# A change to a kernel

A Trainium2 kernel in raw Bass. Each change is traced through the code before it is run; then its result is given, and at the end why.

## The inputs

From the reference program:

~~~python
D_MODEL = 1024
BATCH = 1
SEQ = 512
DEPTH = 2
N_A_LAYERS = DEPTH // 2
N_B_LAYERS = DEPTH - N_A_LAYERS
MLSTM_HEADS = 8
MLSTM_QK_DIM = D_MODEL // 2 // MLSTM_HEADS
MLSTM_V_DIM = D_MODEL // MLSTM_HEADS
MLSTM_CHUNK = 64
MLSTM_SPLITS = [MLSTM_HEADS * MLSTM_QK_DIM, MLSTM_HEADS * MLSTM_QK_DIM, MLSTM_HEADS * MLSTM_V_DIM,
                MLSTM_HEADS * MLSTM_V_DIM, MLSTM_HEADS, MLSTM_HEADS]
MLSTM_IN = sum(MLSTM_SPLITS)
FOX_HEADS = 16
FOX_HEAD_DIM = D_MODEL // FOX_HEADS
FOX_BLOCK = 128
D_FF = 2816
CONV_WIDTH = 3
EPS = 1e-6
GRID_W = 64
CTX_LEN = 256
CHUNK = 128
A_GROUPS = 4
A_W = D_MODEL // 2
A_GROUP_DIM = A_W // A_GROUPS
B_HEAD_DIM = 64
B_W = D_MODEL // 2
B_HEADS = B_W // B_HEAD_DIM
WIN_H = 8
WIN_W = 16
MIX_IN = 2 * A_W + 3 * B_W
MIX_OUT = A_W + B_W
CONV_K = 31
CONV_W = D_MODEL
FFN = 4 * D_MODEL
N_EVEN = (DEPTH + 1) // 2
N_ODD = DEPTH // 2
NEG = -1e30
_drawn_inputs = setup_inputs
def setup_inputs(seed=0):
    out = dict(first_inputs(seed))
    for name, value in second_inputs(seed + 1).items():
        if name != "x":
            out[name + "_2"] = value
    return out
def setup_inputs(seed=0):
    import zlib
    import numpy as np
    out = dict(_drawn_inputs(seed))
    spreads = {}
    factors = {'ctx_2': 7.063,
     'c_ctx_2': 3.069,
     'norm_g_2': 3.366,
     'ln_v_g_2': 8.0,
     'b_sp_2': 7.914,
     'rpb_2': 64.0,
     'b_pw1_2': 35.934,
     'b_dw_2': 26.412,
     'ln_c_g_2': 41.724,
     'ln_c_b_2': 64.0,
     'b_pw2_2': 64.0}
    for name, (base, spread) in spreads.items():
        noise = np.random.default_rng([zlib.crc32(name.encode()), seed]).standard_normal(out[name].shape)
        drawn = base * np.exp(spread * noise) if base else spread * noise
        out[name] = __import__('jax').numpy.asarray(drawn.astype(out[name].dtype))
    for name, factor in factors.items():
        out[name] = (out[name] * factor).astype(out[name].dtype)
    return out
~~~

## The kernel

This version passes the check below. Parts that the changes do not touch are left out, as marked.

~~~python
from contextlib import ExitStack
import concourse.bass as bass
from concourse import mybir
ALU = mybir.AluOpType
ACT = mybir.ActivationFunctionType
AX = mybir.AxisListType
F32 = mybir.dt.float32
F32R = mybir.dt.float32r
P = 128
T = 512
TB = T // P
D = 1024
DT = D // P
# ... lines 14 to 27 left out
def ds(a, n):
    return bass.ds(a, n)
VECTORS = [
    ("norm_mix_pre", 16), ("norm_mix_post", 16), ("norm_ffn_pre", 16), ("norm_ffn_post", 16),
# ... lines 32 to 35 left out
ROW = {}
# ... lines 37 to 41 left out
VBLOCKS = -(-VROWS // P)
# ... lines 43 to 53 left out
def linear_plan():
    stages = [("m_q", 2, 8), ("m_k", 2, 8), ("m_v", 4, 8), ("m_o", 4, 8), ("m_out", 4, 8)]
    def ffn1(layer):
        for part, n in enumerate((8, 8, 6)):
            stages.append((f"f{layer}_up{part}", n, 8))
            stages.append((f"f{layer}_down{part}", 4, n))
    def ffn2(layer):
        for part in range(4):
            stages.append((f"s{layer}_up{part}", 4, 8))
            stages.append((f"s{layer}_down{part}", 4, 8))
    ffn1(0)
    stages.extend([("kv_v", 4, 8), ("kv_k", 4, 8), ("x_q", 4, 8), ("x_g", 4, 8), ("x_out", 4, 8)])
    ffn1(1)
# ... lines 67 to 74 left out
        c += 2 * n
        g += n
    return plan, c
FILLS = ["pre0", "mlstm", "ffn0", "kv", "pre1", "fox", "ffn1", "ctx", "even", "mix", "mlp0", "odd", "conf", "mlp1"]
FILL = {name: 8 * i for i, name in enumerate(FILLS)}
NORMS = ["pre0", "post0", "ffn0", "fpost0", "kv", "post1", "ffn1", "fpost1", "ctx", "even", "mlp0",
# ... lines 81 to 87 stand in the diff
    with ExitStack() as ctx:
        arena = ctx.enter_context(nc.sbuf_tensor("arena", [P, 212736 // 4], F32))
        origin = 16512
        def at(name, offset, shape, dt=F32):
            return nc.alloc_sbuf_tensor_at(name, shape, dt, offset=origin + offset)
        def sem(name):
            return ctx.enter_context(nc.semaphore(name))
        K = 1024
        X = at("X", 0, [P, DT, T])
        Y = at("Y", 16 * K, [P, DT, T])
        H_hi = at("H_hi", 32 * K, [P, DT, T], F32R)
        H_lo = at("H_lo", 48 * K, [P, DT, T], F32R)
# ... lines 100 to 102 left out
        hid_hi = at("hid_hi", 112 * K, [P, DT, T], F32R)
        hid_lo = at("hid_lo", 128 * K, [P, DT, T], F32R)
# ... lines 105 to 107 left out
        VT = at("VT", 184 * K, [P, VBLOCKS * P])
        S = at("S", 188 * K, [P, 4, T])
        SQ = at("SQ", 196 * K, [P, 2, T])
        Dg = at("Dg", 200 * K, [P, TB, P])
        root = Dg[:].rearrange("p b n -> p (b n)")
# ... lines 113 to 125 left out
        gates_T = small("gates_T", [P, 3, TB, 8])
        c_T = small("c_T", [P, TB, 16])
# ... lines 128 to 146 left out
        x_tm = at("x_tm", 16 * K, [P, TB, D])
        v_rows = at("v_rows", 112 * K, [P, VBLOCKS, P])
        gw_raw = at("gw_raw", 16 * K, [P, DT, P])
        gw_hi = at("gw_hi", 20 * K, [P, DT, P], F32R)
        gw_lo = at("gw_lo", 24 * K, [P, DT, P], F32R)
        mQ = at("mQ", 112 * K, [P, 4, T])
        mK = at("mK", 120 * K, [P, 4, T])
        mV = at("mV", 128 * K, [P, TB, D])
        xK = at("xK", 112 * K, [P, DT, T])
        xV = at("xV", 128 * K, [P, TB, D])
        xQ = at("xQ", 144 * K, [P, DT, T])
# ... lines 158 to 166 left out
        xPT0 = at("xPT0", 160 * K, [P, TB, T])
        xPT1 = at("xPT1", 168 * K, [P, TB, T])
        ctx_tm = at("ctx_tm", 16 * K, [P, 2, D])
        ct = at("ct", 24 * K, [P, DT, CTX])
        g_tm = at("g_tm", 24 * K, [P, TB, 512])
        nK = at("nK", 112 * K, [P, 4, T])
        nV = at("nV", 120 * K, [P, TB, 512])
# ... lines 174 to 184 left out
        G = ctx.enter_context(nc.psum_tensor("G", [P, 4, 512], F32))
# ... lines 186 to 189 left out
        chunk_used = sem("chunk_used")
        pair_read = [sem(f"pair_read{p}") for p in range(2)]
        h_ready = sem("h_ready")
        h_hi = sem("h_hi")
        h_lo = sem("h_lo")
        n_sq = sem("n_sq")
        n_ss = sem("n_ss")
        n_sd = sem("n_sd")
        n_row = sem("n_row")
        r_t = sem("r_t")
        x_ready = sem("x_ready")
# ... lines 201 to 216 left out
        g_zero = sem("g_zero")
        g_hi = sem("g_hi")
        g_lo = sem("g_lo")
        g_mm = sem("g_mm")
        f_a = sem("f_a")
# ... lines 222 to 227 stand in the diff
        row_d = sem("row_d")
        row_t = sem("row_t")
        row_c = sem("row_c")
        ml = {k: sem(f"ml_{k}") for k in ("stg", "dg", "bc", "n0", "n1", "s", "e", "p", "num", "sq", "ss", "st",
                                          "y", "nar")}
# ... lines 233 to 239 left out
        TOKENS = [(hid_l, 1), (tb_mm, 2), (tb_e, 4), (cv_pe, 2), (cv_d, 2), (ml["p"], 4)]
# ... lines 241 to 246 left out
        vt = lambda name, t: VT[:, ROW[name] + t:ROW[name] + t + 1]
        def read_of(name, g):
            return (plan[name]["group"] + g) // 2 + 1
        def wait_read(eng, name, g):
            eng.wait_ge(pair_read[g % 2], read_of(name, g))
# ... lines 252 to 255 left out
        used_after = lambda name: 4 + 2 * (plan[name]["group"] + plan[name]["groups"])
        ident4 = ident[:].unsqueeze(1).to_broadcast([P, TB, P])
        def h_ready_wait(eng, name, t):
            eng.wait_ge(h_ready, READY[name] + t + 1)
        def fill_act(act, name, ready, shift, after, n=T, after_upper=None):
            if after:
                act.wait_ge(chunk_used, after)
            for t in range(DT):
                if t == KC and after_upper:
                    act.wait_ge(chunk_used, after_upper)
                h_ready_wait(act, name, t)
                if shift:
                    ins = act.activation(H_hi[:, t, 0:n], S[:, t % 4, 0:n], ACT.Identity, bias=shift(t))
                else:
                    ins = act.activation(H_hi[:, t, 0:n], S[:, t % 4, 0:n], ACT.Copy)
                ins.then_inc(h_hi, 1)
        def fill_dve(dve, name, produce, shift, after, n=T, after_upper=None):
            def low(t):
                if t == KC and after_upper:
                    dve.wait_ge(chunk_used, after_upper)
                dve.wait_ge(h_hi, FILL[name] + t + 1)
                if shift:
                    ins = dve.scalar_tensor_tensor(H_lo[:, t, 0:n], S[:, t % 4, 0:n], shift(t), H_hi[:, t, 0:n],
                                                   ALU.add, ALU.subtract)
                else:
                    ins = dve.tensor_tensor(H_lo[:, t, 0:n], S[:, t % 4, 0:n], H_hi[:, t, 0:n], ALU.subtract)
                ins.then_inc(h_lo, 1)
            if after:
                dve.wait_ge(chunk_used, after)
            for t in range(DT):
                if FILL[name] + t - 3 > 0:
                    dve.wait_ge(h_lo, FILL[name] + t - 3)
                produce(t, S[:, t % 4, 0:n]).then_inc(h_ready, 1)
# ... lines 289 to 291 left out
        def split_act(act, name, ready, src):
            for t in range(DT):
                ready(t)
                act.activation(H_hi[:, t, :], src[:, t, :], ACT.Copy).then_inc(h_hi, 1)
        def split_dve(dve, name, src):
            for t in range(DT):
                dve.wait_ge(h_hi, FILL[name] + t + 1)
                dve.tensor_tensor(H_lo[:, t, :], src[:, t, :], H_hi[:, t, :], ALU.subtract).then_inc(h_lo, 1)
        def squares_act(act, name, src, stage):
            st = plan[stage]
            first = 8 * NORM[name]
            def evacuate(i, p, g):
                wait_read(act, stage, g)
                for m in range(2):
                    if first + m - 1 > 0:
                        act.wait_ge(n_ss, g * 2 + (first + m - 1))
                        act.activation(tok[:, 44 + m:45 + m], eps[:, 0:1], ACT.Copy)
                    act.activation(SQ[:, m:m + 1, :], src[:, ds(g * 2 + m, 1), :], ACT.Square).then_inc(n_sq, 1)
            return evacuate
        def norm_act(act, name, src, ready, blocks=TB):
            i, n = NORM[name], blocks * P
            for t in range(DT if src is not None else 0):
                ready(t)
                if 8 * i + t - 1 > 0:
                    act.wait_ge(n_ss, 8 * i + t - 1)
                act.activation(SQ[:, t % 2, 0:n], src[:, t, 0:n], ACT.Square).then_inc(n_sq, 1)
            act.wait_ge(n_ss, 8 * i + 8)
# ... lines 319 to 324 stand in the diff
        def pre_dve(dve, name, src, gain, shift, after, blocks=TB):
            row = norm_dve(dve, name, blocks)
# ... lines 327 to 333 stand in the diff
                dve.wait_ge(r_t, b - 8 + t + 1)
                dve.tensor_tensor(X[:, t, :], X[:, t, :], S[:, t % 4, :], ALU.add).then_inc(x_ready, 1)
            for t in range(DT):
                if t >= 4:
                    dve.wait_ge(x_ready, b + t - 3)
# ... lines 339 to 345 stand in the diff
            act.activation(w_hi[:, j, :], raw[:, j, :], ACT.Copy).then_inc(hi_done, 1)
        def split_lo(dve, chunk, i, j):
            dve.wait_ge(hi_done, i * 4 + (chunk + j + 1))
            dve.tensor_tensor(w_lo[:, j, :], raw[:, j, :], w_hi[:, j, :], ALU.subtract).then_inc(lo_done, 1)
        def groups(eng, name, split, evacuate):
            st = plan[name]
            def body(i, more):
                for p in range(2):
# ... lines 354 to 356 left out
                    if evacuate:
                        eng.wait_ge(chunk_used, i * 4 + (2 * st["group"] + 2 * p + 6))
# ... lines 359 to 364 left out
        def gate_weights_act(act, n):
            act.wait_ge(g_dma, 32 if n == 0 else 48)
            act.activation(gw_hi[:], gw_raw[:], ACT.Copy).then_inc(g_hi, 1)
        def gate_weights_dve(dve, n):
            dve.wait_ge(g_hi, n + 1)
            dve.tensor_tensor(gw_lo[:], gw_raw[:], gw_hi[:], ALU.subtract).then_inc(g_lo, 1)
        def ffn1_act(act, layer):
            base = HIDDEN[f"f{layer}"]
            cw = ROW["ffn_conv_w"] + 132 * layer
            cb = ROW["ffn_conv_b"] + 44 * layer
            for part in range(3):
                def up(i, p, g):
                    u = g + (base + 8 * part)
# ... lines 378 to 386 stand in the diff
                groups(act, f"f{layer}_up{part}", split_hi, up)
                if part == 2:
                    act.preload_act_table_set(LN_EXP)
                def down(i, p, g):
                    act.activation(two(Y, g), G[:, 2 * p:2 * p + 2, :], ACT.Copy).then_inc(pair_read[p], 1)
                groups(act, f"f{layer}_down{part}", split_hi,
                       (down, None, squares_act(act, f"fpost{layer}", Y, f"f{layer}_down2"))[part])
        def ffn1_dve(dve, link, layer):
            base = HIDDEN[f"f{layer}"]
            cw = ROW["ffn_conv_w"] + 132 * layer
            for part in range(3):
                def up(i, p, g):
                    u = g + (base + 8 * part)
# ... lines 400 to 416 stand in the diff
                    dve.tensor_tensor(hid_lo[:, ds(g, 1), :], S[:, 3:4, :], hid_hi[:, ds(g, 1), :],
                                      ALU.subtract).then_inc(hid_l, 1)
                groups(dve, f"f{layer}_up{part}", split_lo, up)
                def down(i, p, g):
                    y = two(Y, g)
                    wait_read(dve, f"f{layer}_down{part - 1}", g)
                    dve.tensor_tensor(y, G[:, 2 * p:2 * p + 2, :], y, ALU.add).then_inc(pair_read[p], 1)
                groups(dve, f"f{layer}_down{part}", split_lo, down if part else None)
        w_mod, MCH = a["w_mod_2"], 256
        def pool_mod(pool):
            pool.wait_ge(cs_ready, 1)
            pool.tensor_tensor(cs[:], cs[:], VT[:, ROW["c_2"]:ROW["c_2"] + 16], ALU.mult).then_inc(pool_c, 1)
# ... lines 429 to 431 left out
            def load(layer, half, first, g):
                src = w_mod[layer].rearrange("(k p) n -> p k n", p=P)[:, 4 * half:4 * half + 4,
                                                                      ds(g * MCH + first, MCH)]
                pool.dma_start(mod_w[:, half], src).then_inc(mod_landed[half], 16)
            def run(layer, vec, count, acc):
                for half in range(2):
                    load(layer, half, 0, 0)
                def body(i, more):
# ... lines 440 to 442 left out
                    for half in range(2):
# ... lines 444 to 447 left out
                        step(pool.tensor_tensor(w[:, 0:2], w[:, 0:2], w[:, 2:4], ALU.add), 3 * half + 2)
                        dst = mod_t[:] if half == 0 else w[:, 0]
                        step(pool.tensor_tensor(dst, w[:, 0], w[:, 1], ALU.add), 3 * half + 3)
                        if more and half == 0:
                            load(layer, 0, MCH, i)
                    step(pool.tensor_tensor(acc[:, ds(i * MCH, MCH)], mod_t[:], mod_w[:, 1, 0], ALU.add), 7)
# ... lines 454 to 463 left out
            pool.wait_ge(chunk_used, used_after("f1_up2"))
# ... lines 465 to 472 left out
            pool.wait_ge(x_ready, RESIDS["fpost1"] + 8)
            pool.dma_start(ctx_tm[:], a["ctx_2"].rearrange("a (b p) d -> p (a b) d", p=P)).then_inc(ctx_dma, 16)
            pool.wait_ge(h_lo, FILL["even"] + 8)
            pool.dma_start(S[:, 0, :].rearrange("p (g q) -> p g q", g=4),
# ... lines 477 to 480 left out
        def mod_columns(pe, layer, first, end):
            if first == 0:
                pe.wait_ge(mod_done, layer + 1)
            for j in range(first, end):
# ... lines 485 to 489 left out
        def mod_first(dve, link, layer):
# ... lines 491 to 494 left out
            if layer == 0:
                link(dve.tensor_tensor(cmod[:], M[:, 3, 48:64], VT[:, b:b + 16], ALU.add))
                link(dve.scalar_tensor_tensor(cgain[:], cmod[:, 8:16], 1.0, VT[:, gr:gr + 8], ALU.add, ALU.mult))
            link(dve.tensor_tensor(mod[:, 0:16], M[:, 3, 0:16], VT[:, b:b + 16], ALU.add))
            dve.scalar_tensor_tensor(gain1[:], mod[:, 8:16], 1.0, VT[:, gr:gr + 8], ALU.add,
                                     ALU.mult).then_inc(mod_ok, 1)
        def mod_rest(dve, link, layer):
# ... lines 502 to 506 left out
            link(dve.tensor_tensor(mod[:, 16:48], M[:, 3, 16:48], VT[:, b + 16:b + 48], ALU.add))
            if layer == 1:
                link(dve.tensor_tensor(gb[:], mod[:, 16:24], VT[:, ROW["b_pw2_2"]:ROW["b_pw2_2"] + 8], ALU.mult))
# ... lines 510 to 554 left out
        def mlstm_act(act):
            act.wait_ge(g_mm, 1)
            act.wait_ge(chunk_used, used_after("m_o"))
            act.wait_ge(h_lo, FILL["pre0"] + 8)
            act.activation(rows[0:8, 0, :], M[0:8, 2, :], ACT.Identity, bias=b_m[:, 0:1]).then_inc(row_a, 1)
            act.activation(rows[0:8, 1, :], M[32:40, 2, :], ACT.Copy).then_inc(row_a, 1)
# ... lines 561 to 563 left out
            act.activation(rows[0:8, 9, :], rows[0:8, 2, :], ACT.Ln, bias=1.0).then_inc(row_a, 1)
            act.wait_ge(row_c, 1)
            act.activation(rows[0:8, 10, :], rows[0:8, 7, :], ACT.Exp, scale=-1.0).then_inc(row_c, 1)
            for i in range(0, 4):
                for e in range(2):
# ... lines 569 to 571 left out
                    act.activation(N0, M[:, 1, :], ACT.Copy, scale=-1.0).then_inc(ml["n0"], 1)
                    act.wait_ge(ml["n0"], h + 2)
                    act.wait_ge(ml["n1"], h + 2)
                    for s in range(TB):
                        act.wait_ge(ml["p"], h * 4 + (s + 3))
                        bias = gates_T[:, 0, s, ds(h, 1)]
# ... lines 578 to 583 left out
                    act.activation(SQ[:, 0, :], M[:, 2, :], ACT.Square).then_inc(ml["sq"], 1)
            act.wait_ge(ml["nar"], 1)
            act.activation(n3[:], n3[:], ACT.Sqrt, bias=eps[:], scale=1.0 / P).then_inc(ml["nar"], 1)
            fill_act(act, "mlstm", None, None, None)
        def mlstm_dve(dve, link):
            dve.wait_ge(chunk_used, used_after("m_o"))
# ... lines 590 to 600 left out
            dve.tensor_tensor(rows[0:8, 7, :], rows[0:8, 4, :], rows[0:8, 6, :], ALU.add).then_inc(row_c, 1)
# ... lines 602 to 604 left out
            for i in range(0, 4):
# ... lines 606 to 610 left out
                for e in range(2):
# ... lines 612 to 617 left out
                    dve.tensor_tensor(N1.rearrange("p (b n) -> p b n", b=4),
                                      mask_st[:].unsqueeze(1).to_broadcast([P, TB, P]),
                                      N0.rearrange("p (b n) -> p b n", b=4), ALU.add).then_inc(ml["n1"], 1)
# ... lines 621 to 650 left out
        fox = dict(d=fx, pairs=8, Kp=att[:, 0:512], Qp=att[:, 512:1024],
# ... lines 652 to 731 left out
        def soft_act(act, c):
            d, ctx_keys = c["d"], c is near
            def exps(h, b):
                act.wait_ge(d["m"], h * 4 + (b + 5))
                lg = c["Lg"]
                if ctx_keys:
                    act.activation(lg[:, b, 0:T], lg[:, b, 0:T], ACT.Exp, bias=mx[:, b, 1:2], scale=-1.0,
                                   accum_out=rsum[:, b, 0:1])
                    one = act.activation(lg[:, b, T:T + CTX], G[:, 2 * (b % 2) + 1, 0:CTX], ACT.Exp,
                                         bias=mx[:, b, 1:2], accum_out=rsum[:, b, 1:2])
                else:
                    one = act.activation(lg[:, b, 0:(b + 1) * P], lg[:, b, 0:(b + 1) * P], ACT.Exp,
                                         bias=mx[:, b, 1:2], scale=-1.0, accum_out=rsum[:, b, 0:1])
                one.then_inc(d["e"], 1)
            def turned(h, e, b):
# ... lines 747 to 751 left out
                act.activation(c["PT"][e][:, 0:n, b * P:b * P + P],
                               src[:, 0:n * P].rearrange("p (s n) -> p s n", n=P), ACT.Copy).then_inc(d["pt"], 1)
            def row(h, e):
                act.wait_ge(d["bc"], h + 2)
                act.activation(c["N0"][:, e, :], M[:, 1, :], ACT.Copy).then_inc(d["n0"], 1)
# ... lines 757 to 862 left out
        def fox_act(act):
            act.wait_ge(g_mm, 2)
            act.wait_ge(chunk_used, used_after("x_g"))
            act.wait_ge(h_lo, FILL["pre1"] + 8)
            act.activation(rows[0:16, 1, :], M[0:16, 2, :], ACT.Identity, bias=b_x[:, 0:1]).then_inc(row_a, 1)
# ... lines 868 to 870 left out
            act.activation(rows[0:16, 9, :], rows[0:16, 2, :], ACT.Ln, bias=1.0).then_inc(row_a, 1)
            act.wait_ge(row_t, 2)
            soft_act(act, fox)
            split_act(act, "fox", lambda t: act.wait_ge(fx["y"], 17), Y)
        def fox_dve(dve, link):
            dve.wait_ge(chunk_used, used_after("x_g"))
# ... lines 877 to 883 left out
            dve.tensor_tensor_scan(rows[0:16, 4, :], rows[0:16, 8, :], rows[0:16, 3, :], 0.0, ALU.mult,
                                   ALU.add).then_inc(row_c, 2)
# ... lines 886 to 939 left out
        def bias_act(act):
            act.wait_ge(tb_t, 1)
            act.wait_ge(chunk_used, used_after("f1_up2"))
            t = M[:, 2, 0:120].rearrange("p (h r) -> p h r", r=15)
            act.activation(rm[0:32], t[0:32, :, 1:15], ACT.Copy).then_inc(tb_r, 1)
            act.activation(rm[32:64], t[32:64, :, 0:14], ACT.Copy).then_inc(tb_r, 1)
# ... lines 946 to 949 left out
            for i in range(0, 2):
                for q in range(2):
                    for r in range(4):
# ... lines 953 to 956 left out
                        act.activation(tv[:, ds(i * 32 + (16 * q + 4 * r), 4), :],
                                       G[:, r, 0:448].rearrange("p (k y) -> p k y", y=112),
                                       ACT.Copy).then_inc(tb_e, 1)
# ... lines 960 to 975 left out
        def even_act(act):
            act.wait_ge(sg_t, 1)
            act.activation(S[:, 1, :], M[:, 2, :], ACT.Copy).then_inc(sg_w, 1)
            act.wait_ge(sg_bc, 1)
            act.wait_ge(chunk_used, used_after("n_v"))
            act.activation(N0, M[:, 1, :], ACT.Copy).then_inc(sg_b, 1)
            act.wait_ge(sg_v, 1)
            act.activation(bn[:, :, 1:2], bn[:, :, 1:2], ACT.Sqrt, bias=eps[:, 0:1]).then_inc(sg_r, 1)
            act.preload_act_table_set(LN_EXP)
            soft_act(act, near)
            split_act(act, "mix", lambda t: act.wait_ge(na["y"], 9), Y)
        def even_dve(dve, link):
# ... lines 988 to 990 left out
            dve.wait_ge(chunk_used, used_after("n_v"))
# ... lines 992 to 1028 left out
        def add_to_x(dve, name, mod, first, behind=None):
            def evacuate(i, p, g):
# ... lines 1031 to 1036 left out
                one.then_inc(pair_read[p], 1)
            groups(dve, name, split_lo, evacuate)
        def ffn2_act(act, layer, then):
            for part in range(4):
                base = HIDDEN[f"s{layer}"] + 4 * part
                def up(i, p, g):
                    act.wait_ge(hid_l, g + (base + 1))
                    act.activation(S[:, 0:2, :], G[:, 2 * p:2 * p + 2, :], ACT.Relu).then_inc(pair_read[p], 1)
                    act.wait_ge(f_m, g + (base + 1))
                    act.activation(two(hid_hi, g), S[:, 2:4, :], ACT.Copy).then_inc(hid_h, 1)
# ... lines 1047 to 1051 left out
        def ffn2_dve(dve, link, layer):
            for part in range(4):
                base = HIDDEN[f"s{layer}"] + 4 * part
                def up(i, p, g):
                    wait_read(dve, f"s{layer}_up{part}", g)
                    dve.tensor_tensor(S[:, 2:4, :], S[:, 0:2, :], S[:, 0:2, :], ALU.mult).then_inc(f_m, 1)
                    dve.wait_ge(hid_h, g + (base + 1))
                    dve.tensor_tensor(two(hid_lo, g), S[:, 2:4, :], two(hid_hi, g), ALU.subtract).then_inc(hid_l, 1)
# ... lines 1060 to 1064 left out
        def second_pe(pe, linear, norm, from_h, spread, squares_behind):
# ... lines 1066 to 1084 left out
            def ffn2(layer, then):
                for part in range(4):
                    base = HIDDEN[f"s{layer}"] + 4 * part
# ... lines 1088 to 1090 left out
                    linear(f"s{layer}_down{part}", hid_hi, hid_lo,
                           need=lambda t, base=base: pe.wait_ge(hid_l, base + t // 2 + 2),
# ... lines 1093 to 1120 left out
        def second_act(act):
            bias_act(act)
            act.wait_ge(mod_ok, 2)
            norm_act(act, "ctx", ct, lambda t: act.wait_ge(ct_c, t + 1), 2)
# ... lines 1125 to 1129 left out
            act.wait_ge(x_ready, RESIDS["fpost1"] + 8)
# ... lines 1131 to 1146 left out
            def glu(i, p, g):
                act.wait_ge(pair_read[p], first_use("p_1", g))
                act.activation(S[:, p, :], G[:, 2 * p + 1, :], ACT.Sigmoid,
                               bias=VT[:, ds(g + (ROW["b_pw1_2"] + 8), 1)]).then_inc(glu_a, 1)
            groups(act, "p_1", split_hi, glu)
            act.preload_act_table_set(LN_EXP)
            norm_act(act, "conf", Y, lambda t: act.wait_ge(cv_m, t + 1))
            for t in range(DT):
                act.wait_ge(cv_t, t + 1)
                act.activation(Y[:, t, :], S[:, t % 4, :], ACT.Silu, bias=vt("ln_c_b_2", t)).then_inc(cv_y, 1)
# ... lines 1157 to 1166 left out
            for t in range(DT):
                act.wait_ge(fin_m, t + 1)
                act.activation(x_tm[:, :, t * P:t * P + P], G[:, t % 4, :].rearrange("p (b n) -> p b n", b=4),
                               ACT.Copy).then_inc(fin_c, 1)
        def split_one(act, t):
            act.wait_ge(cv_y, t + 1)
            act.activation(H_hi[:, t, :], Y[:, t, :], ACT.Copy).then_inc(h_hi, 1)
        def plain(act, name, dst, src=None, func=ACT.Copy, scale=1.0, then=None):
            def evacuate(i, p, g):
                s = src(p) if src else G[:, 2 * p:2 * p + 2, :]
                act.activation(dst(g), s, func, scale=scale).then_inc(pair_read[p], 1)
# ... lines 1178 to 1180 left out
        def second_dve(dve, link):
# ... lines 1182 to 1185 left out
            dve.wait_ge(x_ready, RESIDS["fpost1"] + 8)
# ... lines 1187 to 1197 left out
            dve.wait_ge(chunk_used, used_after("s0_down3"))
# ... lines 1199 to 1202 left out
            def total(g, p):
                dve.wait_ge(cv_pe, g + 3)
                y = Y[:, ds(g, 1), :]
                dve.tensor_tensor(y, y, M[:, 2 + p:3 + p, :], ALU.add).then_inc(cv_d, 1)
            def glu(i, p, g):
                dve.wait_ge(glu_a, g + 1)
                dve.wait_ge(cv_pe, g + 1)
                dve.scalar_tensor_tensor(yp[:, p:p + 1, PAD:PAD + T], G[:, 2 * p:2 * p + 1, :],
                                         VT[:, ds(g + ROW["b_pw1_2"], 1)], S[:, p:p + 1, :], ALU.add,
                                         ALU.mult).then_inc(pair_read[p], 1)
                wait_read(dve, "p_1", g)
                y, other = Y[:, ds(g, 1), :], S[:, 2:3, :]
                tap = lambda j: VT[:, ds(g + (ROW["w_dw_2"] + 8 * j), 1)]
# ... lines 1216 to 1225 left out
                dve.tensor_tensor(y, y, other, ALU.add).then_inc(cv_v, 1)
# ... lines 1227 to 1230 left out
            for t in range(DT):
                dve.scalar_tensor_tensor(Y[:, t, :], M[:, 1, :], -1.0 / D, Y[:, t, :], ALU.mult,
                                         ALU.add).then_inc(cv_m, 1)
# ... lines 1234 to 1238 left out
            def low(t):
                dve.wait_ge(h_hi, FILL["conf"] + t + 1)
                dve.tensor_tensor(H_lo[:, t, :], Y[:, t, :], H_hi[:, t, :], ALU.subtract).then_inc(h_lo, 1)
# ... lines 1242 to 1260 left out
        def _(sp):
# ... lines 1262 to 1307 left out
            load_stage("m_out", cols(a["mlstm_w_out"].rearrange("a d n -> (a d) n"), 0))
            def ffn1(layer):
                for part, n in enumerate((8, 8, 6)):
                    load_stage(f"f{layer}_up{part}", pairs(a["ffn_w_up"][layer], 8 * P * part, FF1))
                    down = a["ffn_w_down"][layer][8 * P * part:8 * P * part + n * P, :]
                    load_stage(f"f{layer}_down{part}", cols(down, 0))
            ffn1(0)
# ... lines 1315 to 1318 left out
            load_stage("x_out", cols(a["fox_w_out"][0], 0))
            ffn1(1)
            second_loads(sp, load_stage, cols, pairs)
        @block.gpsimd
        def _(pool):
            pool.memset(v_rows[:], 0.0).then_inc(setup_p, 1)
            pool.memset(ones[:], 1.0).then_inc(chunk_used, 4)
# ... lines 1326 to 1329 left out
            pool.wait_ge(chunk_used, used_after("s0_down3"))
            taps = VT[:, ROW["w_dw_2"]:ROW["w_dw_2"] + 8 * CONV_K].rearrange("p (j t) -> p j t", t=8)
            for i in range(0, DT // 2):
# ... lines 1333 to 1338 left out
        def _(pe):
            def linear(name, hi, lo, mode="F", need=None, n=T, behind=None):
                st = plan[name]
                def body(i, first):
                    for p in range(2):
                        if first_use(name, i * 2 + p):
                            pe.wait_ge(pair_read[p], first_use(name, i * 2 + p))
                        for j in range(2):
                            c = 2 * p + j
                            pe.wait_ge(lo_done, i * 4 + (st["chunk"] + c + 5))
                            nk = min(KC, st["ktiles"] - KC * j)
                            wh = w_hi[:, c, :].rearrange("p (k n) -> p k n", k=KC)
                            wl = w_lo[:, c, :].rearrange("p (k n) -> p k n", k=KC)
                            if mode == "F":
                                for k in range(nk):
                                    for m in range(2):
                                        t = KC * j + k
                                        if p == 0 and m == 0:
                                            need(t)
                                        ms = slice(m * P, m * P + P)
                                        for q, (lw, rh) in enumerate(((wh, hi), (wh, lo), (wl, hi))):
                                            mm = pe.matmul(G[:, 2 * p + m, 0:n], lw[:, k, ms], rh[:, t, 0:n],
                                                           start=(t == 0 and q == 0),
                                                           stop=(t == st["ktiles"] - 1 and q == 2),
                                                           skip_group_check=True)
                            else:
                                for b in range(n // P):
                                    bs = slice(b * P, b * P + P)
                                    for k in range(nk):
                                        t = KC * j + k
                                        if p == 0 and b == 0:
                                            need(t)
                                        for q, (lh, rw) in enumerate(((hi, wh), (lo, wh), (hi, wl))):
                                            mm = pe.matmul(G[:, 2 * p + b // 2, (b % 2) * GC:(b % 2) * GC + GC],
                                                           lh[:, t, bs], rw[:, k, :],
                                                           start=(t == 0 and q == 0 and b % 2 == 0),
                                                           stop=(t == st["ktiles"] - 1 and q == 2 and b % 2 == 1),
                                                           skip_group_check=True)
                            mm.then_inc(chunk_used, 1)
                        if behind and not (first and p == 0):
                            behind(i * 2 + (p - 1), 1 - p)
                for i in range(st["groups"] // 2):
                    body(i, i == 0)
                if behind:
                    behind(st["groups"] - 1, 1)
            def from_h(fill):
                return lambda t: pe.wait_ge(h_lo, FILL[fill] + t + 1)
            def squares_behind(name):
                first = 8 * NORM[name]
                def behind(g, p):
                    start = g == 0
                    for m in range(2):
                        pe.wait_ge(n_sq, g * 2 + (first + m + 1))
                        if start and m == 0:
                            pe.wait_ge(n_sd, NORM[name])
                        pe.matmul(M[:, 0, :], ones[:], SQ[:, m, :], start=(start and m == 0),
                                  stop=(g == 3 and m == 1),
# ... lines 1396 to 1405 stand in the diff
                    pe.matmul(M[:, 0, 0:blocks * P], ones[:], SQ[:, t % 2, 0:blocks * P], start=(t == 0),
                              stop=(t == 7)).then_inc(n_ss, 1)
            def spread(diag_ready, value, sent, blocks=TB):
                pe.wait_ge(diag_ready, value)
                pe.matmul(M[:, 1, 0:blocks * P], ones[:], Dg[:, 0:blocks, :].rearrange("p b n -> p (b n)"),
                          start=True, stop=True).then_inc(sent, 1)
            def gate_rows(first, fill):
                pe.wait_ge(g_lo, first + 1)
                for t in range(DT):
                    pe.wait_ge(h_lo, FILL[fill] + t + 1)
                    for q, (lw, rh) in enumerate(((gw_hi, H_hi), (gw_hi, H_lo), (gw_lo, H_hi))):
# ... lines 1417 to 1420 left out
            pe.wait_ge(chunk_used, 4)
            pe.wait_ge(v_dma, 16 * VECTOR_DMAS)
            for r in range(VBLOCKS):
                mm = pe.transpose(G[:, r // 4, (r % 4) * P:(r % 4) * P + P], v_rows[:, r, :], ident[:])
            mm.then_inc(setup_t, 1)
            pe.wait_ge(x_dma, 16)
            for t in range(DT):
                if t >= 2:
                    pe.wait_ge(x_ready, t - 1)
                for b in range(TB):
                    mm = pe.transpose(M[:, 2 + t % 2, b * P:b * P + P], x_tm[:, b, t * P:t * P + P], ident[:])
                mm.then_inc(setup_t, 1)
            norm("pre0")
            pe.wait_ge(setup_c, 1)
            h0 = from_h("pre0")
            linear("m_q", H_hi, H_lo, need=h0)
            linear("m_k", H_hi, H_lo, need=h0)
            gate_rows(0, "pre0")
            linear("m_v", H_hi, H_lo, "T", need=h0)
            linear("m_o", H_hi, H_lo, need=h0)
            mlstm_pe(pe, spread)
            linear("m_out", H_hi, H_lo, need=from_h("mlstm"), behind=squares_behind("post0"))
# ... lines 1443 to 1453 stand in the diff
            mod_columns(pe, 0, 44, 64)
            linear("kv_v", H_hi, H_lo, "T", need=from_h("kv"))
            gate_rows(1, "kv")
            linear("kv_k", H_hi, H_lo, need=from_h("kv"))
            linear("x_q", H_hi, H_lo, need=from_h("pre1"))
# ... lines 1459 to 1465 stand in the diff
        def _(act):
            act.wait_ge(c_dma, 80)
            act.wait_ge(lo_done, 4)
            act.wait_ge(setup_t, 1)
            act.activation(VT[:], G[:, 0:2, :].rearrange("p a n -> p (a n)")[:, 0:VBLOCKS * P],
                           ACT.Copy).then_inc(setup_c, 1)
            act.wait_ge(setup_c, 1)
            act.activation(cs[:], VT[:, ROW["c_2"]:ROW["c_2"] + 16], ACT.Sigmoid).then_inc(cs_ready, 1)
# ... lines 1474 to 1476 left out
            norm_act(act, "pre0", X, lambda t: act.wait_ge(x_ready, t + 1))
            fill_act(act, "pre0", None, None, None)
            plain(act, "m_q", lambda g: two(mQ, g), None, ACT.Copy, 0.125)
            plain(act, "m_k", lambda g: two(mK, g))
            tokens_out = lambda p: G[:, 2 * p:2 * p + 2, :].rearrange("p a (b n) -> p (a b) n", b=2)
            gate_weights_act(act, 0)
            plain(act, "m_v", lambda g: mV[:, :, ds(g * GC, GC)], tokens_out)
            act.wait_ge(g_mm, 1)
            plain(act, "m_o", lambda g: two(Y, g), None, ACT.Sigmoid)
            act.preload_act_table_set(LN_EXP)
            mlstm_act(act)
            act.preload_act_table_set(LN_EXP)
            plain(act, "m_out", lambda g: two(Y, g), then=squares_act(act, "post0", Y, "m_out"))
# ... lines 1490 to 1497 stand in the diff
            act.wait_ge(g_zero, 1)
            act.dma_start(gw_raw[:, :, 0:16], a["kv_w"].rearrange("(k p) n -> p k n", p=P)[:, :, 2048:2064],
                          allow_slow_non_contiguous=True).then_inc(g_dma, 16)
            fill_act(act, "kv", None, None, used_after("f0_up2"))
            gate_weights_act(act, 1)
            plain(act, "kv_v", lambda g: xV[:, :, ds(g * GC, GC)], tokens_out)
            plain(act, "kv_k", lambda g: two(xK, g))
            fill_act(act, "pre1", None, None, used_after("kv_k") - 1, T, used_after("kv_k"))
            act.wait_ge(mod_s, 1)
            plain(act, "x_q", lambda g: two(xQ, g), None, ACT.Copy, 0.125)
            plain(act, "x_g", lambda g: two(Y, g), None, ACT.Sigmoid)
            act.preload_act_table_set(LN_EXP)
# ... lines 1510 to 1517 stand in the diff
        @block.vector
        def _(dve):
            link = Chain(dve, chain_d)
            for n, (s, v) in enumerate(TOKENS):
                dve.memset(tok[:, 8 + n:9 + n], 0.0).then_inc(s, v)
            dve.wait_ge(c_dma, 80)
            for t in range(DT):
                dve.wait_ge(setup_t, t + 2)
                dve.tensor_copy(X[:, t, :], M[:, 2 + t % 2, :]).then_inc(x_ready, 1)
# ... lines 1527 to 1529 left out
            pre_dve(dve, "pre0", X, lambda t: vt("norm_mix_pre", t), None, None)
            groups(dve, "m_q", split_lo, None)
            groups(dve, "m_k", split_lo, None)
            gate_weights_dve(dve, 0)
            groups(dve, "m_v", split_lo, None)
# ... lines 1535 to 1542 stand in the diff
            dve.memset(gw_raw[:], 0.0).then_inc(g_zero, 1)
            pre_dve(dve, "kv", X, lambda t: vt("kv_norm", t), None, used_after("f0_up2"))
            gate_weights_dve(dve, 1)
            mod_first(dve, link, 0)
            mod_rest(dve, link, 0)
            groups(dve, "kv_v", split_lo, None)
            groups(dve, "kv_k", split_lo, None)
            fill_dve(dve, "pre1", lambda t, dst: dve.scalar_tensor_tensor(dst, X[:, t, :], vt("norm_mix_pre", 8 + t),
                                                                          root, ALU.mult, ALU.mult),
                     None, used_after("kv_k") - 1, T, used_after("kv_k"))
            groups(dve, "x_q", split_lo, None)
# ... lines 1554 to 1561 stand in the diff
class Chain:
    def __init__(self, engine, semaphore):
        self.engine, self.semaphore, self.n = engine, semaphore, 0
    def __call__(self, ins):
        ins.then_inc(self.semaphore, 1)
        self.n += 1
# ... lines 1568 to 1607 left out
~~~

## The check

Each version is built for the chip and then run in the instruction-level simulator with its race detector on. The run must end, and the outputs must be finite and agree with the reference within bounds. A version can fail by a data race, a semaphore race, a deadlock, NaN or inf, wrong values, a read of memory that it has not written, or a refusal by the build. The simulator fills memory that was never written with NaN and refuses most reads of bytes that still belong to an earlier tile.

## Change 1, to the kernel above

~~~diff
--- before.py
+++ after.py
@@ -81,7 +81,7 @@
          "odd", "conf", "mlp1", "final"]
 NORM = {name: i for i, name in enumerate(NORMS)}
 RESIDS = {"post0": 8, "fpost0": 16, "post1": 24, "fpost1": 32}
-READY = {name: 8 * i for i, name in enumerate(f for f in FILLS if f not in ("fox", "mix", "conf"))}
+READY = {name: 8 * i for i, name in enumerate(f for f in FILLS if f not in ("fox", "mix", "conf", "ffn0", "ffn1"))}
 HIDDEN = {"f0": 0, "f1": 22, "s0": 44, "s1": 60}
 def build(nc, a, out, consts):
     plan, chunks = linear_plan()
@@ -222,6 +222,7 @@
         f_d = sem("f_d")
         f_g = sem("f_g")
         f_m = sem("f_m")
+        f_u = sem("f_u")
         hid_h = sem("hid_h")
         hid_l = sem("hid_l")
         row_a = sem("row_a")
@@ -319,6 +320,21 @@
             act.activation(root[:, 0:n], M[:, 0, 0:n], ACT.Ln, bias=eps[:, 0:1], scale=1.0 / D).then_inc(n_sd, 1)
             act.wait_ge(n_sd, i + 1)
             act.activation(root[:, 0:n], root[:, 0:n], ACT.Exp, scale=-0.5).then_inc(n_row, 1)
+        def unscaled_act(act, name, source, layer, after):
+            first = 8 * NORM[name]
+            for t in range(DT):
+                act.wait_ge(x_ready, RESIDS[source] + t + 1)
+                act.wait_ge(n_ss, first + t - 1)
+                act.activation(SQ[:, t % 2, :], X[:, t, :], ACT.Square).then_inc(n_sq, 1)
+                if t == 0:
+                    act.wait_ge(chunk_used, after)
+                act.activation(H_hi[:, t, :], X[:, t, :], ACT.Copy,
+                               scale=vt("norm_ffn_pre", 8 * layer + t)).then_inc(h_hi, 1)
+            norm_act(act, name, None, None)
+        def unscaled_dve(dve, name, layer, t):
+            dve.wait_ge(h_hi, FILL[name] + t + 1)
+            dve.scalar_tensor_tensor(H_lo[:, t, :], X[:, t, :], vt("norm_ffn_pre", 8 * layer + t), H_hi[:, t, :],
+                                     ALU.mult, ALU.subtract).then_inc(h_lo, 1)
         def norm_dve(dve, name, blocks=TB):
             dve.wait_ge(n_row, NORM[name] + 1)
             return root[:, 0:blocks * P]
@@ -327,7 +343,7 @@
             n = blocks * P
             fill_dve(dve, name, lambda t, dst: dve.scalar_tensor_tensor(dst, src[:, t, 0:n], gain(t), row, ALU.mult,
                                                                         ALU.mult), shift, after, n)
-        def residual_dve(dve, name, gain):
+        def residual_dve(dve, name, gain, between=None):
             row = norm_dve(dve, name)
             b = RESIDS[name]
             def add(t):
@@ -339,7 +355,12 @@
                 dve.scalar_tensor_tensor(S[:, t % 4, :], Y[:, t, :], gain(t), row, ALU.mult, ALU.mult).then_inc(r_t, 1)
                 if t:
                     add(t - 1)
+                if between and t >= 2:
+                    between(t - 2)
             add(7)
+            if between:
+                between(6)
+                between(7)
         def split_hi(act, chunk, i, j):
             act.wait_ge(raw_landed[j], i * 32 + 32 * (chunk // 4 + 1))
             act.wait_ge(chunk_used, i * 4 + (chunk + j + 1))
@@ -378,9 +399,13 @@
                     act.wait_ge(hid_l, g + (base + 8 * part) + 1)
                     for h in range(2):
                         t = g + (8 * part + 22 * h)
-                        act.activation(S[:, h, :], G[:, 2 * p + h, :], ACT.Identity, bias=VT[:, ds(t + cb, 1)],
+                        if h:
+                            wait_read(act, f"f{layer}_up{part}", g)
+                        else:
+                            act.wait_ge(f_u, u + 1)
+                        act.activation(S[:, h, :], SQ[:, h, :], ACT.Identity, bias=VT[:, ds(t + cb, 1)],
                                        scale=VT[:, ds(t + (cw + 88), 1)]).then_inc(f_a, 1)
-                    act.wait_ge(f_d, u * 3 + 2)
+                    act.wait_ge(f_d, u * 4 + 2)
                     act.activation(S[:, 2, :], S[:, 0, :], ACT.Gelu_apprx_tanh).then_inc(f_g, 1)
                     act.wait_ge(f_m, u + 1)
                     act.activation(hid_hi[:, ds(g, 1), :], S[:, 3:4, :], ACT.Copy).then_inc(hid_h, 1)
@@ -400,17 +425,23 @@
                     def tap(h, j):
                         w = VT[:, ds(g + (8 * part + 22 * h + cw + 44 * j), 1)]
                         k = 2 - j
-                        return dve.scalar_tensor_tensor(S[:, h, k:T], G[:, 2 * p + h, 0:T - k], w, S[:, h, k:T],
+                        return dve.scalar_tensor_tensor(S[:, h, k:T], SQ[:, h, 0:T - k], w, S[:, h, k:T],
                                                         ALU.mult, ALU.add)
+                    if part == 0 and g == 0:
+                        dve.wait_ge(n_row, NORM[f"ffn{layer}"] + 1)
+                    if u > base:
+                        dve.wait_ge(hid_l, u + 1)
+                    dve.tensor_tensor(SQ[:, 0, :], G[:, 2 * p, :], root, ALU.mult).then_inc(f_u, 1)
+                    dve.tensor_tensor(SQ[:, 1, :], G[:, 2 * p + 1, :], root, ALU.mult).then_inc(pair_read[p], 1)
                     dve.wait_ge(f_a, u * 2 + 1)
                     tap(0, 1).then_inc(f_d, 1)
-                    dve.wait_ge(f_d, u * 3 + 1)
+                    dve.wait_ge(f_d, u * 4 + 1)
                     tap(0, 0).then_inc(f_d, 1)
                     dve.wait_ge(f_a, u * 2 + 2)
                     tap(1, 1).then_inc(f_d, 1)
-                    dve.wait_ge(f_d, u * 3 + 3)
-                    tap(1, 0).then_inc(pair_read[p], 1)
-                    wait_read(dve, f"f{layer}_up{part}", g)
+                    dve.wait_ge(f_d, u * 4 + 3)
+                    tap(1, 0).then_inc(f_d, 1)
+                    dve.wait_ge(f_d, u * 4 + 4)
                     dve.wait_ge(f_g, u + 1)
                     dve.tensor_tensor(S[:, 3, :], S[:, 1, :], S[:, 2, :], ALU.mult).then_inc(f_m, 1)
                     dve.wait_ge(hid_h, u + 1)
@@ -1396,10 +1427,13 @@
                                   skip_group_check=True).then_inc(n_ss, 1)
                 return behind
             def norm(name, blocks=TB, between=None):
-                i = NORM[name]
                 for t in range(DT):
                     if between:
                         between(t)
+                    norm_tile(name, t, blocks)
+            def norm_tile(name, t, blocks=TB):
+                i = NORM[name]
+                for t in (t,):
                     pe.wait_ge(n_sq, 8 * i + t + 1)
                     if t == 0 and i:
                         pe.wait_ge(n_sd, i)
@@ -1443,11 +1477,16 @@
             def ffn1(layer):
                 base = HIDDEN[f"f{layer}"]
                 for part in range(3):
-                    linear(f"f{layer}_up{part}", H_hi, H_lo, need=from_h(f"ffn{layer}"))
+                    summed = set()
+                    def need(t):
+                        if part == 0 and t not in summed:
+                            summed.add(t)
+                            norm_tile(f"ffn{layer}", t)
+                        pe.wait_ge(h_lo, FILL[f"ffn{layer}"] + t + 1)
+                    linear(f"f{layer}_up{part}", H_hi, H_lo, need=need)
                     linear(f"f{layer}_down{part}", hid_hi, hid_lo,
                            need=lambda t, part=part: pe.wait_ge(hid_l, base + 8 * part + t + 2),
                            behind=squares_behind(f"fpost{layer}") if part == 2 else None)
-            norm("ffn0")
             ffn1(0)
             mod_columns(pe, 0, 0, 20)
             norm("kv", between=lambda t: mod_columns(pe, 0, 20 + 3 * t, 23 + 3 * t))
@@ -1459,7 +1498,6 @@
             linear("x_g", H_hi, H_lo, need=from_h("pre1"))
             fox_pe(pe)
             linear("x_out", H_hi, H_lo, need=from_h("fox"), behind=squares_behind("post1"))
-            norm("ffn1")
             ffn1(1)
             second_pe(pe, linear, norm, from_h, spread, squares_behind)
         @block.scalar
@@ -1490,8 +1528,7 @@
             def x_from(name):
                 return lambda t: act.wait_ge(x_ready, RESIDS[name] + t + 1)
             norm_act(act, "post0", None, None)
-            norm_act(act, "ffn0", X, x_from("post0"))
-            fill_act(act, "ffn0", None, None, used_after("m_out"))
+            unscaled_act(act, "ffn0", "post0", 0, used_after("m_out"))
             ffn1_act(act, 0)
             norm_act(act, "fpost0", None, None)
             norm_act(act, "kv", X, x_from("fpost0"))
@@ -1510,8 +1547,7 @@
             fox_act(act)
             plain(act, "x_out", lambda g: two(Y, g), then=squares_act(act, "post1", Y, "x_out"))
             norm_act(act, "post1", None, None)
-            norm_act(act, "ffn1", X, x_from("post1"))
-            fill_act(act, "ffn1", None, None, used_after("x_out"))
+            unscaled_act(act, "ffn1", "post1", 1, used_after("x_out"))
             ffn1_act(act, 1)
             norm_act(act, "fpost1", None, None)
             second_act(act)
@@ -1535,8 +1571,8 @@
             groups(dve, "m_o", split_lo, None)
             mlstm_dve(dve, link)
             groups(dve, "m_out", split_lo, None)
-            residual_dve(dve, "post0", lambda t: vt("norm_mix_post", t))
-            pre_dve(dve, "ffn0", X, lambda t: vt("norm_ffn_pre", t), None, used_after("m_out"))
+            residual_dve(dve, "post0", lambda t: vt("norm_mix_post", t),
+                         lambda t: unscaled_dve(dve, "ffn0", 0, t))
             ffn1_dve(dve, link, 0)
             residual_dve(dve, "fpost0", lambda t: vt("norm_ffn_post", t))
             dve.wait_ge(x_ready, RESIDS["fpost0"] + 8)
@@ -1554,8 +1590,8 @@
             groups(dve, "x_g", split_lo, None)
             fox_dve(dve, link)
             groups(dve, "x_out", split_lo, None)
-            residual_dve(dve, "post1", lambda t: vt("norm_mix_post", 8 + t))
-            pre_dve(dve, "ffn1", X, lambda t: vt("norm_ffn_pre", 8 + t), None, used_after("x_out"))
+            residual_dve(dve, "post1", lambda t: vt("norm_mix_post", 8 + t),
+                         lambda t: unscaled_dve(dve, "ffn1", 1, t))
             ffn1_dve(dve, link, 1)
             residual_dve(dve, "fpost1", lambda t: vt("norm_ffn_post", 8 + t))
             second_dve(dve, link)
~~~

### Trace

1. The hunks in order.
 - READY drops ffn0 and ffn1, which changes the `h_ready` thresholds.
 - A semaphore `f_u` is added.
 - `unscaled_act` writes SQ and H_hi with `n_sq` and `h_hi`. `unscaled_dve` writes H_lo with `h_lo`.
 - `residual_dve` gains `between`.
 - ffn1_act `up` reads SQ instead of G. Its `f_d` factor goes from 3 to 4.
 - ffn1_dve `up` writes SQ = G * root and moves the `pair_read` increment. The taps read SQ.
 - `norm` is split into `norm_tile`. PE ffn1 calls it from `need`, and both norm calls are removed.
 - The act and dve call sites of both layers are replaced.

2. READY and `h_ready`. The old fill did `produce(...).then_inc(h_ready, 1)` eight times per ffn name, and those calls are gone. The filtered list is pre0 0, mlstm 8, kv 16, pre1 24, ctx 32, and so on. kv's first wait is 17, and 16 increments precede it. `h_hi` and `h_lo` still rise by eight per ffn name, so FILL stays right: ffn0 is 16, and its values run 17 to 24. Counts agree.

3. Can the new chain lock? Act tile t waits `n_ss >= first+t-1`, which needs PE tiles 0..t-2 summed. PE sums tile t-2 in `need(t-2)`, after it passed `h_lo` for t-3.
 - t=0: the wait is first-1, met by post0's eight.
 - t=2: needs sum 0. PE needs `n_sq` first+1.
 - t=7: needs sum 5. PE first passed h_lo of tile 4, which DVE wrote before it waits for h_hi of tile 7.
 - DVE `between(0)` runs after `add(1)`. Act tile 1 needs x_ready 2 of this residual, already issued. `between(6)` and `between(7)` follow `add(7)`. No cycle among these.

4. PE reaches `need(0)` only after `lo_done >= chunk+5`, that is, once the first up0 chunk is split. Would that split sit behind the residual on DVE? The split calls inside `groups` (lines 354 to 356) are left out. If a stage split only its own chunks, DVE at tile 2 would wait on act, act on PE, and PE on DVE. Printed hints: the wait in split_hi for chunk c is `chunk_used >= c+1`, with 4 preloaded, which permits four chunks ahead. Three unprinted lines in both act and dve before pre0 leave room for a first split. The printed lines force neither arrangement; this remains the main uncertainty. Without running ahead, the evacuation wait for its own chunks would serialise split and matmul.

5. Chunk 1 of the pair is needed at t=4 (KC k-tiles per chunk). It belongs to the same set of four, so the answer of step 4 covers it.

6. `summed` is made per part, and only part 0 sums. `need` is called for p==0, m==0 in every i. In i=0 tiles 0..7 are summed once; in i=1 the set skips them. Tile 0 waits `n_sd >= i`, so the previous Ln has read M bank 0. G matmuls lie between sums, but in other banks, so the accumulation bits of M bank 0 are untouched, as the Trainium skill's PSUM page gives the zero region as one bank.

7. SQ in the norm. Tile t writes SQ[t%2] after `n_ss >= first+t-1`, the sum of tile t-2. Tile 0 overwrites the slot of post0's m=0, covered by first-1. Closed.

8. H_hi is written after `chunk_used >= used_after("m_out")`, taken at t=0. H_lo follows `h_hi`, so it inherits the order. X[:, t] is read by act after `x_ready` b+t+1 and by DVE after h_hi, which act sent after that same wait.

9. root. Ln for ffn0 overwrites it while DVE may read it for post0? Act waits for n_ss of all eight, hence for x_ready 8, hence for the product `r_t` 8. All eight readers are finished. During up stages root is only read. The next write is fpost's Ln, after down2. `n_row` gates the first DVE read at part 0, g 0.

10. S. The residual's last S read ends in x_ready 8, which act has waited for before ffn1_act writes S[:, 0]. The old fill's protection is replaced.

11. The up loop, u=0: act passes hid_l 1 (token). DVE writes SQ[0], f_u 1, then SQ[1], pair_read. Act waits f_u 1, f_a 1; then wait_read, f_a 2. Taps give f_d 1, 2, 3, 4, waited at 1, 3 and 4; Gelu waits 2. DVE then waits `f_g`, sends `f_m`, waits `hid_h`, and writes hid_l 2.
 - u=1: DVE waits hid_l 2, so the old taps have ended; act's SQ reads ended with f_a 2. f_d base 4.
 - u=22 (layer 1): f_u 23, f_d 88+2, matching 22 times 4. The `u > base` skip is covered by n_row.
 - u=43: f_d ends at 176. No cycle.

12. `pair_read` now comes from the second multiply only. Does the first G read end before it? The skill describes VectorE's queue as strict FIFO, and both are the same shape on one pipe. Act's G reads are gone. One increment per pair remains, so read_of holds, and PE then fills only banks already read.

13. Next SQ user: fpost's squares, on act. Act passed `f_m` of the last unit, sent after f_d u*4+4, so every tap has read SQ. Closed.

14. Mathematics: root varies per token only, so W(gXr) = (WgX)r. SQ is scaled before the time-shifted taps, so each shifted token has its own r. Bias is added after. The result matches.

15. Legality: one PSUM input with root in SBUF is allowed. Copy with a [P,1] scale is within what the skill says ACTIVATE takes. `g == 0` needs a Python integer, and `pair_read[g % 2]` already demands one.

16. Weighing. The riskiest new access is H_lo filling that depends on PE sums inside `linear`. It is closed by step 3, provided splits run ahead of their stage as the wait offsets suggest. SQ reuse is closed by `hid_l`, `f_a` and `f_d u*4+4`. The forecast is a pass, with deadlock as the remaining risk.

Verdict before the run: it passes the check (chance of passing: 80 in 100).

### Result

The version passed the check. It also gave the right result on a Trainium2 chip.

## Why change 1 passed

A near version failed with a data race:

~~~text
RaceCondition: Single-core race (core 0)
WRITE(SQ_63) without proper synchronization with prior op READ(SQ_63) which is PE instruction #1362, but this WRITE is only synchronized with PE instructions through #1347.
Prior Instruction I-3791 :  PE Matmult wait:S[n_sq]>=19 out=[dt.float32@M_set:[[2048, 128], [1, 512]]] in=[dt.float32@SQ_63_set:[[1024, 128], [1, 512]], dt.float32@ones_68_set:[[128, 128], [1, 128]]] start_tensor_calc=False stop_tensor_calc=False tile_size=(128, 128) tile_position=(0, 0)  update:S[n_ss]++1
[cut]
~~~

From that version to this one:

~~~diff
--- before.py
+++ after.py
@@ -1478,6 +1478,8 @@
                 base = HIDDEN[f"f{layer}"]
                 for part in range(3):
+                    summed = set()
                     def need(t):
-                        if part == 0:
+                        if part == 0 and t not in summed:
+                            summed.add(t)
                             norm_tile(f"ffn{layer}", t)
                         pe.wait_ge(h_lo, FILL[f"ffn{layer}"] + t + 1)
~~~

The place most easily broken is the sum of squares moved inside `linear`. `need(t)` is called for `p == 0` in every `body(i)`, but SQ holds the squares only during the first body. Once the eight sums give `n_row`, DVE reuses SQ: `dve.tensor_tensor(SQ[:, 0, :], G[:, 2 * p, :], root, ALU.mult)`. That write waits for `n_row` and later `hid_l`, and neither covers another sum on PE. `if part == 0 and t not in summed:` leaves one sum per tile, all ended before `n_row`.

The near version tests only `part == 0`. In the second and later bodies `norm_tile` runs again, and its `n_sq` wait is already met. The message fits: ffn0 has index 2 and `8 * i + t + 1` is 19 at t = 2, a matmul into M with start False that reads SQ. Its WRITE(SQ_63) is ordered with PE only through #1347, while the read is #1362. The message does not name the writer; likely it is DVE's scaled copy, since the first body's reads are all covered by `n_ss`. The repeats would also raise `n_ss` beyond the eight counts that later waits assume; that effect is not run. The rule, a write needs proper synchronization with the earlier read, comes from the message.

The trace in hindsight. Step 6 decided it: the set makes the sums run once, in i=0, and later bodies skip them. Steps 9 and 11 complete it, with `n_row` before the first DVE write of SQ and `hid_l` before the later ones. Step 16 named the H_lo cycle as the riskiest access and did not mention the set. Steps 4 and 5 rested on the left-out lines of `groups` for splits that run ahead; the pass settles that no deadlock arises there. The chip run gave the right result too.

To carry over. When work that must run once is moved into a callback such as `need`, count how often the loop calls it, and check that each repeat's reads are ordered before the buffer's next writer.
